# A change to a kernel

A Trainium2 kernel in raw Bass. Each change is traced through the code before it is run; then its result is given, and at the end why.

## The inputs

From the reference program:

~~~python
D_MODEL = 1024
BATCH = 1
SEQ = 256
DEPTH = 2
N_MIXERS = 2
N_ATTN_LAYERS = (DEPTH + 1) // 2
N_POOL_LAYERS = DEPTH // 2
N_HEADS = 16
QK_NOPE_DIM = 64
QK_ROPE_DIM = 32
V_HEAD_DIM = 64
Q_LORA_RANK = 256
KV_LORA_RANK = 128
ROPE_THETA = 10000.0
Q_BLOCK = 128
POOL_WINDOWS = (2, 4, 8, 16)
N_POOL_GROUPS = 4
POOL_GROUP_DIM = D_MODEL // N_POOL_GROUPS
N_EXPERT_GROUPS = 8
EXPERTS_PER_GROUP = 8
N_EXPERTS = N_EXPERT_GROUPS * EXPERTS_PER_GROUP
TOP_K_IN_GROUP = 2
D_EXPERT = 256
EXPERT_BLOCK = 128
DEEPNORM_ALPHA = (2 * DEPTH) ** 0.25
DEEPNORM_BETA = (8 * DEPTH) ** -0.25
LN_EPS = 1e-5
RMS_EPS = 1e-6
N_MEM = 256
EPS = 1e-6
NEG_INF = -1e30
DIFF_HEADS = 8
DIFF_QK_DIM = 64
DIFF_V_DIM = 2 * DIFF_QK_DIM
DIFF_QK_WIDTH = 2 * DIFF_HEADS * DIFF_QK_DIM
DIFF_WIDTH = DIFF_HEADS * DIFF_V_DIM
DIL_GROUPS = ((128, 1), (512, 4), (2048, 16))
N_DIL_GROUPS = len(DIL_GROUPS)
DIL_HEADS = 4
DIL_HEAD_DIM = 128
DIL_WIDTH = DIL_HEADS * DIL_HEAD_DIM
MEM_HEADS = 4
def setup_inputs(seed=0):
    out = dict(first_inputs(seed))
    for name, value in second_inputs(seed + 1).items():
        if name != "x":
            out[name + "_2"] = value
    return out
def setup_inputs(seed=0):
    import zlib
    import numpy as np
    out = dict(_drawn_inputs(seed))
    spreads = {}
    factors = {'mla_q_norm': 8.0,
     'mla_kv_norm': 8.0,
     'moe_b_grp': 8.0,
     'moe_b_exp': 8.0,
     'g_norm_2': 4.153,
     'diff_lambda_2': 2.995,
     'g_mem_2': 8.0,
     'g_final_2': 2.835}
    for name, (base, spread) in spreads.items():
        noise = np.random.default_rng([zlib.crc32(name.encode()), seed]).standard_normal(out[name].shape)
        drawn = base * np.exp(spread * noise) if base else spread * noise
        out[name] = __import__('jax').numpy.asarray(drawn.astype(out[name].dtype))
    for name, factor in factors.items():
        out[name] = (out[name] * factor).astype(out[name].dtype)
    return out
~~~

## The kernel

This version passes the check below. Parts that the changes do not touch are left out, as marked.

~~~python
from contextlib import ExitStack
import concourse.bass as bass
import numpy as np
from concourse import mybir
F32 = mybir.dt.float32
I32 = mybir.dt.int32
ALU = mybir.AluOpType
ACT = mybir.ActivationFunctionType
X = mybir.AxisListType.X
P = 128
T = 256
TT = T // P
D = 1024
KD = D // P
# ... lines 15 to 17 left out
QL, KVL, ROPE, NOPE, VD, NH = 256, 128, 32, 64, 64, 16
# ... lines 19 to 25 left out
NG, EG = 8, 8
NE = NG * EG
FE = 256
# ... lines 29 to 31 left out
GROUPS = NE // EB
UPW = 2 * KD * FE
DNW = FE // P * D
UPS, DNS = 5, 8
RINGW = 24576
WINDOWS = (2, 4, 8, 16)
PG = D // len(WINDOWS)
# ... lines 39 to 41 left out
MH = 4
CW = 512
CHUNK = KD * CW
# ... lines 45 to 49 left out
    half, exact = BUCKETS // 2, BUCKETS // 4
# ... lines 51 to 84 left out
TILES = dict(diff=KD, dil=LH, mem=MH, merged=KD)
# ... lines 86 to 90 left out
    for _, job, after in PLAN:
# ... lines 92 to 103 left out
    before = (p[:, None] < p[None, :]) * 1.0
# ... lines 105 to 119 left out
    return small.astype(np.float32), band.reshape(P, -1).astype(np.float32)
PI_A = 6.28125
PI_B = float(np.float32(np.round((TWO_PI - PI_A) * 2.0 ** 22) / 2.0 ** 22))
PI_C = float(np.float32(TWO_PI - PI_A - PI_B))
def build(nc, a, out):
    ctx = ExitStack()
    with ctx:
        def sb(name, words, dt=F32):
            return ctx.enter_context(nc.sbuf_tensor(name, [P, words], dt))
        sems = {}
        def sem(name):
            if name not in sems:
                sems[name] = ctx.enter_context(nc.semaphore(name))
            return sems[name]
        ps = ctx.enter_context(nc.psum_tensor("ps", [P, 8, 512], F32))
        ring = sb("ring", RINGW)
        x_tm = sb("x_tm", TT * D)[:, :].rearrange("p (t d) -> p t d", t=TT)
        xT = sb("xT", KD * T)[:, :].rearrange("p (k t) -> p k t", k=KD)
        consts = sb("consts", 3 * P + SL + 8 + SWEEPS + SW + RH)
        AW = 21888
        arena = sb("arena", AW)
        nsw_i = sb("nsw_i", 4, I32)
        pos_i = sb("pos_i", TT, I32)
        tiny = sb("tiny", 640)
        gap_rows = sb("gap_rows", GAPS)
        o = 0
        views = []
        for w in (P, P, P, SL, 8, SWEEPS, SW, RH):
            views.append(consts[:, o:o + w])
            o += w
        ident, before, ones, place, falling, sweep_floor, causal, freq = views
        def carve(buf, start, *dims):
            n = int(np.prod(dims))
            v = buf[:, start:start + n]
            if len(dims) == 2:
                v = v.rearrange("p (a b) -> p a b", a=dims[0])
            if len(dims) == 3:
                v = v.rearrange("p (a b c) -> p a b c", a=dims[0], b=dims[1])
            return v
        def places(buf, start, end, *sizes):
            got, at = [], start
            for dims in sizes:
                got.append(carve(buf, at, *dims))
                at += int(np.prod(dims))
            assert at <= end, (at, end)
            return got
        def over(ap, axis, n):
            s = list(ap.shape)
            s.insert(axis, n)
            return ap.unsqueeze(axis).to_broadcast(s)
        win, wuq, wukv, qtm, kT, v_tm, lat, cT, S, PT, qg, kvg = places(
            arena, 0, AW, (KD, LAT), (TT, NH * QH), (2 * NH * NOPE,), (TT, NH + 1, QH), (NH, T), (TT, D), (TT, LAT),
            (3, T), (3, SW), (2, SW), (QL,), (KVL,))
        o_T = carve(arena, TT * D, KD, T)
        gain = carve(arena, 2 * TT * D, D)
        shift = carve(arena, 2 * TT * D + D, D)
        wo, qT = places(ring, 3 * UPW, RINGW, (KD, D), (NH, T))
        DN0 = AW - (DNS - 2) * DNW
        up_slots = [ring[:, s * UPW:(s + 1) * UPW] for s in range(UPS)]
# ... lines 179 to 186 stand in the diff
        (Pm, CT, C, wr, br, lg, E1, E2, A, rank, Gt, tmp) = places(
            arena, 2 * TT * D + 2 * D, DN0, (2, TT * P), (TT * P,), (T,), (KD, NG + NE), (NG + NE,), (TT, NG + NE),
            (TT, NE), (TT, NE), (TT, NE), (TT, NE), (TT, NE), (TT, NE))
        xs = xT.rearrange("p k t -> p (k t)").rearrange("p (b k s) -> p b k s", b=2, k=KD)
        _tiny = [0]
        def tiny_at(*dims):
            v = carve(tiny, _tiny[0], *dims)
            _tiny[0] += int(np.prod(dims))
            assert _tiny[0] <= 640
            return v
        ssq = tiny_at(3 * TT)
        ang = tiny_at(TT, RH)
        kk = tiny_at(2, TT * RH)
        rr = tiny_at(2, TT * RH)
        cs = tiny_at(2, TT * RH)
        posf = tiny_at(TT)
        nmx = tiny_at(3, TT)
        den = tiny_at(3, TT)
        rden = tiny_at(3, TT)
        gmax, gx, gs, m1, m2, tx, rat, dn, g1, g2 = [tiny_at(TT) for _ in range(10)]
        geq, goh, es, eeq, o1, o2 = [tiny_at(TT, 8) for _ in range(6)]
        cmax = tiny_at(1)
        swf = tiny_at(SWEEPS)
# ... lines 210 to 216 stand in the diff
        x_kp = x_tm.rearrange("p t (k q) -> p t k q", k=KD)
        x_qk = x_tm.rearrange("p t (k q) -> p t q k", k=KD)
        goh_e = tiny_at(TT, 8)
        vare, rt, rt2 = [tiny_at(3 * TT) for _ in range(3)]
        rope_tmp = carve(arena, 0, 4, (NH + 1) * RH)
# ... lines 222 to 231 stand in the diff
        tail = CRINGS * CHUNK
        bias, mkT, mv = places(ring, tail, RINGW, (LG * LH, TT * T), (MH, T), (TT, MH * HD))
        ZB = KD * D + 0
        dqk, dv, dgt, lqk, lv, lgt, S3, PT3 = places(
            arena, 0, AW, (2 * KD, T), (TT, D), (TT, D), (2 * LG * LH, T), (TT, LG * LH * HD), (TT, LH * HD),
            (LG, TT * T), (LG, TT * T))
        oaT, mqT, mgt = places(arena, 0, 4096, (KD, T), (MH, T), (TT, MH * HD))
        gates = carve(arena, 4096, TT, D)
        merged = dgt
        h_tm, g_x, x_sq = places(arena, 12288, AW - 3072, (TT, D), (D,), (2 * TT, CW))
        obT, omT, mergedT = places(arena, 8192, 8192 + 6144, (LH, T), (MH, T), (KD, T))
        gate_of = dict(diff=dgt, dil=lgt, mem=mgt)
        turned_of = dict(diff=oaT, dil=obT, mem=omT, merged=mergedT)
        flat_S, flat_PT = (b.rearrange("p a b -> p (a b)") for b in (S, PT))
        lam_in = carve(flat_S, 0, DEPTH * 4, DQ)
        lam_prod = carve(flat_S, DEPTH * 4 * DQ, DEPTH * 2, DQ)
        lam_dot, lam_exp = tiny_at(DEPTH, 2), tiny_at(DEPTH, 2)
        lam_neg, lam_rest = tiny_at(DEPTH), tiny_at(DEPTH)
        _tiny[0] = 0
        ssq4 = tiny_at(2 * TT)
        rms = tiny_at(TT)
        ssq16 = tiny_at(DH, TT)
        nmx3, den3, rden3 = tiny_at(4), tiny_at(4), tiny_at(4)
        vare3, rt3, rt4 = tiny_at(16), tiny_at(16), tiny_at(16)
        assert _tiny[0] <= 320
        bias_mask, bias_onehot = gap_rows[:, :], flat_PT[:, 0:GAPS]
        rel_sb = flat_PT[:, GAPS:GAPS + BIASES]
        gap_bias = nc.dram_tensor("gap_bias", (BIASES, P, GAPS), F32).ap()
        memT_dram = nc.dram_tensor("memT_dram", (P, KD * T), F32).ap()
        mk_dram = nc.dram_tensor("mk_dram", (DEPTH, P, MH * T), F32).ap()
        mv_dram = nc.dram_tensor("mv_dram", (DEPTH, P, TT * MH * HD), F32).ap()
        block = ctx.enter_context(nc.Block())
        class Chain:
            def __init__(self, eng, name, base=0):
                self.eng, self.sem, self.n, self.base = eng, sem(name), 0, base
            def __call__(self, ins):
                self.n += 1
                ins.then_inc(self.sem, 1)
                self.eng.wait_ge(self.sem, self.base + self.n)
        def products(l, n):
            return l * NHALF + n
        def turns(l, what):
            return 2 + l * NTURN + TURN0[what]
        def wait_taken(eng, l, chunk):
            for n in (AT[chunk, HALVES[chunk] - 1], AT[chunk, HALVES[chunk] - 2]):
                eng.wait_ge(sem(f"bank_taken{n % 2}"), l * (NHALF // 2) + n // 2 + 2)
        def chunk_source(l, chunk):
            name, c = chunk
            cols = slice(c * CW, (c + 1) * CW)
            if name == "w_in":
                return a["w_in"][l, :, cols].rearrange("(p k) n -> p k n", k=KD)
            if name in ("br_diff", "w_out"):
                return a[name if name == "w_out" else "w_" + name][l, :, cols].rearrange("(k p) n -> p k n", p=P)
            return a["w_" + name][l].rearrange("(k p) n -> p k n", p=P)
        def sp_second(sp, uses):
            for l in range(DEPTH):
                for i, (chunk, _, _) in enumerate(PLAN):
# ... lines 289 to 294 left out
                    else:
                        sp.wait_ge(sem("up"), uses * NE + (NE - CRINGS + 1 + i))
# ... lines 297 to 300 left out
        def pe_second(pe):
# ... lines 302 to 361 left out
            def product(l, i, half, k0=0, k1=KD):
# ... lines 363 to 375 left out
                elif name in ("br_dil", "br_mem"):
                    x_, w = (obT if name == "br_dil" else omT), cslots_wide[s]
                    t, cc = half // 2, half % 2
                    for k in range(KD // 2):
                        m = nc.tensor.matmul(bank, x_[:, k, t * P:(t + 1) * P], w[:, k, cc * CW:(cc + 1) * CW],
# ... lines 381 to 439 left out
        def act_second(act):
# ... lines 441 to 453 left out
            def squares(l, t):
                for c in range(2):
                    j = 2 * t + c
                    act.wait_ge(sem("x_new"), 2 * TT * l + j + 1)
                    nc.scalar.activation(x_sq[:, j, :], x_tm[:, t, c * CW:(c + 1) * CW], ACT.Square,
# ... lines 459 to 476 left out
            def take(l, i, half):
# ... lines 478 to 486 left out
                elif c < 6:
                    nc.scalar.copy(dv[:, half, (c - 4) * CW:(c - 3) * CW], bank).then_inc(taken, 1)
# ... lines 489 to 491 left out
                elif 14 <= c < 17:
                    nc.scalar.copy(lv[:, half, (c - 14) * CW:(c - 13) * CW], bank).then_inc(taken, 1)
                elif c == 18:
                    nc.scalar.copy(mqT[:, 2 * half:2 * half + 2, :], two).then_inc(taken, 1)
                elif c >= 20:
                    if c in (22, 24) and half == 0:
                        wait_taken(act, l, chunk_of(*{22: ("br_diff", 1), 24: ("br_dil", 0)}[c]))
                    nc.scalar.activation(gates[:, half, (c % 2) * CW:(c % 2 + 1) * CW], bank, ACT.Tanh,
                                         scale=0.5).then_inc(taken, 1)
                else:
                    g = dgt[:, half, (c - 6) * CW:(c - 5) * CW] if c < 8 else (lgt if c == 17 else mgt)[:, half, :]
# ... lines 503 to 566 left out
        def dve_second(v):
            ch = Chain(v, "dve_chain2")
            def norm_x(l, t):
# ... lines 570 to 572 left out
                ch(nc.vector.tensor_scalar(vare3[:, rms_at(t)], rms[:, rms_at(t)], 1.0 / D, 1e-6, ALU.mult, ALU.add))
# ... lines 574 to 581 left out
            for l in range(DEPTH):
# ... lines 583 to 644 left out
                def take(i, half):
                    (name, c), n = PLAN[i][0], AT[i, half]
                    bank, taken = ps[:, n % 2, :], sem(f"bank_taken{n % 2}")
                    if name == "w_in" and c in (6, 7, 17, 19):
                        gate_n[0] += 1
                        v.wait_ge(sem("tanh_ready"), l * 8 + gate_n[0])
                        g = dgt[:, half, (c - 6) * CW:(c - 5) * CW] if c < 8 else (lgt if c == 17 else mgt)[:, half, :]
                        ch(nc.vector.scalar_tensor_tensor(g, g, 1.0, bank, ALU.add, ALU.mult))
                        v.sem_inc(taken, 1)
                    elif name.startswith("br_"):
                        if name == "br_diff":
                            t, cols = half, slice(c * CW, (c + 1) * CW)
# ... lines 657 to 659 left out
                        else:
                            t, cols = half // 2, slice((half % 2) * CW, (half % 2 + 1) * CW)
# ... lines 662 to 674 left out
                    elif name == "w_out":
                        v.wait_ge(sem("bank_full"), products(l, n + 1))
                        part = x_tm[:, half, c * CW:(c + 1) * CW]
# ... lines 678 to 693 left out
        def pool_second(pool):
            def load_gain(src):
                pool.dma_start(g_x, src.partition_broadcast(P)).then_inc(sem("g_in"), 16)
            def load_mem(l):
                pool.dma_start(mkT, mk_dram[l].rearrange("p (h t) -> p h t", h=MH)).then_inc(sem("mkv_in"), 16)
# ... lines 699 to 721 left out
        def load_up(sp, layer, e):
            w, got = up_slots[up_slot(layer, e)], sem(f"up_in{up_slot(layer, e)}")
            n1 = KD * FE
            sp.dma_start(w[:, 0:n1], a["moe_w1"][layer, e].rearrange("(p k) f -> p (k f)", k=KD)).then_inc(got, 16)
            sp.dma_start(w[:, n1:], a["moe_w3"][layer, e].rearrange("(p k) f -> p (k f)", k=KD)).then_inc(got, 16)
        def load_down(sp, layer, e):
            w, got = dn_slots[dn_slot(layer, e)], sem(f"dn_in{dn_slot(layer, e)}")
            sp.dma_start(w,
                         a["moe_w2"][layer, e].rearrange("(p k) f -> p (k f)", p=P)).then_inc(got, 16)
# ... lines 731 to 735 left out
            for c0, src_ in ((0, a["moe_b_grp"]), (NG, a["moe_b_exp"])):
                sp.dma_start(br[:, c0:c0 + src_.shape[1]], src_[layer].partition_broadcast(P)).then_inc(
                    sem("route_in"), 16)
        def load_ln(sp, layer, half, g_, s_):
            for dst, src in ((g_, a["ln_g"]), (s_, a["ln_b"])):
                sp.dma_start(dst, src[layer, half].partition_broadcast(P)).then_inc(sem(f"ln_in{2 * layer + half}"), 16)
        def load_experts(sp, layer, i):
            for e in range(UPS, NE):
                sp.wait_ge(sem("up"), i * NE + e - UPS + 1)
                load_up(sp, layer, e)
                if e >= DNS:
                    sp.wait_ge(sem("down"), i * (2 * GROUPS) + 2 * ((e - DNS) // EB + 1))
                    load_down(sp, layer, e)
        def load_again(sp, layer, i):
            for e in range(NE):
                sp.wait_ge(sem("up"), i * NE + (max(u for u in range(NE) if u % UPS == e % UPS) + 1 - NE
                                                        if e < UPS else e - UPS + 1))
                load_up(sp, layer, e)
                sp.wait_ge(sem("down"), i * (2 * GROUPS) + (
                    2 * (max(u for u in range(NE) if u % DNS == e % DNS) // EB + 1 - GROUPS) if e < DNS
                    else 2 * ((e - DNS) // EB + 1)))
                load_down(sp, layer, e)
        def load_mem_w(sp, layer, c):
            w = (mk_w, mv_w)[c][layer]
            sp.dma_start(w, a["w_mem_kv"][layer, :, c * CW:(c + 1) * CW].rearrange("(p k) n -> p k n", k=KD)).then_inc(
                sem(f"mkv_w{c}"), 16)
        @block.sync
        def _(sp):
            x_rows = a["x"][0].rearrange("(t p) d -> p t d", p=P)
            sp.dma_start(ident, a["small"][:, 0:P]).then_inc(sem("ident_in"), 16)
            sp.dma_start(x_tm[:, 0, :], x_rows[:, 0, :]).then_inc(sem("x0_in"), 16)
            sp.dma_start(win, a["mla_w_in"][0].rearrange("(p k) n -> p k n", k=KD)).then_inc(sem("win_in"), 16)
            sp.dma_start(x_tm[:, 1, :], x_rows[:, 1, :]).then_inc(sem("x1_in"), 16)
            sp.dma_start(pos_i[:, :], a["positions"][0].rearrange("(t p) -> p t", p=P),
                         allow_slow_non_contiguous=True).then_inc(sem("pos_in"), 16)
            sp.dma_start(consts[:, P:], a["small"][:, P:]).then_inc(sem("const_in"), 16)
            sp.dma_start(mem_tm, a["mem"][0].rearrange("(t p) d -> p t d", p=P)).then_inc(sem("mem_in"), 16)
            sp.dma_start(qg, a["mla_q_norm"][0].partition_broadcast(P)).then_inc(sem("norm_in"), 16)
            sp.dma_start(kvg, a["mla_kv_norm"][0].partition_broadcast(P)).then_inc(sem("norm_in"), 16)
            sp.dma_start(wuq, a["mla_w_uq"][0].rearrange("(k p) n -> p k n", p=P)).then_inc(sem("wuq_in"), 16)
            sp.dma_start(rel_sb[0:BUCKETS, :], a["rel_bias"]).then_inc(sem("gap_in"), 16)
            sp.dma_start(bias_mask, a["gap_consts"][:, 0:GAPS]).then_inc(sem("gap_in"), 16)
            sp.dma_start(bias_onehot, a["gap_consts"][:, GAPS:]).then_inc(sem("gap_in"), 16)
            sp.dma_start(gm, a["g_mem"].rearrange("l (p k) -> p l k", k=KD), allow_slow_non_contiguous=True).then_inc(
                sem("gm_in"), 16)
            sp.dma_start(wukv, a["mla_w_ukv"][0]).then_inc(sem("wukv_in"), 16)
            sp.dma_start(lam_in.rearrange("p a b -> p (a b)"),
                         a["diff_lambda"].rearrange("l a d -> (l a d)").partition_broadcast(P)).then_inc(sem("lam_in"), 16)
            load_mem_w(sp, 0, 0)
            sp.dma_start(wo, a["mla_w_o"][0].rearrange("(k p) n -> p k n", p=P)).then_inc(sem("wo_in"), 16)
            load_mem_w(sp, 0, 1)
            sp.wait_ge(sem("q_ps"), 8)
            load_ln(sp, 0, 0, gain, shift)
# ... lines 789 to 807 stand in the diff
            sp.wait_ge(sem("routed"), 1)
            nsw = sp.value_load(nsw_i[0:1, 0:1], min_val=1, max_val=SWEEPS)
            with sp.If(nsw > 1):
                with sp.Fori(1, nsw) as i:
                    load_again(sp, 0, i)
            with sp.Else():
                sp.nop()
            pw, pband, pb, psc = pool_places
            done = sp.value_load(nsw_i[0:1, 3:4], min_val=0, max_val=SWEEPS - 1)
            sp.wait_ge(sem("up"), done * NE + NE - 4)
            sp.dma_start(pband, a["band"]).then_inc(sem("pool_in"), 16)
            sp.dma_start(pw, a["pool_w"][0].rearrange("g (k p) n -> p g k n", p=P)).then_inc(sem("pool_in"), 16)
            sp.wait_ge(sem("up"), done * NE + NE - 1)
            load_mem_w(sp, 1, 0)
            load_mem_w(sp, 1, 1)
            sp.wait_ge(sem("up"), done * NE + NE)
            sp.wait_ge(sem("memT_out"), 16)
            sp.dma_start(memT_of[1], memT_dram.rearrange("p (k t) -> p k t", k=KD)).then_inc(sem("memT_in"), 16)
            load_up(sp, 1, 0)
            sp.wait_ge(sem("down"), done * (2 * GROUPS) + 2 * GROUPS - 2)
            for dst_, src_ in ((pb, a["pool_b"]), (psc, a["pool_scale"])):
                sp.dma_start(dst_, src_[0].partition_broadcast(P)).then_inc(sem("pool_in"), 16)
            load_ln(sp, 1, 0, pool_gain, pool_shift)
            sp.wait_ge(sem("down"), nsw * (2 * GROUPS))
            for e in range(6):
                load_down(sp, 1, e)
            sp.wait_ge(sem("mkv_ps"), 6)
            load_up(sp, 1, 1)
            sp.wait_ge(sem("ln_done"), 2)
            load_ln(sp, 1, 1, gain, shift)
            sp.wait_ge(sem("ln_done"), 3)
            load_up(sp, 1, 4)
            load_down(sp, 1, 6)
            load_down(sp, 1, 7)
            sp.wait_ge(sem("mkv_ps"), 8)
            load_up(sp, 1, 2)
            sp.wait_ge(sem("mk_out"), 32)
            load_up(sp, 1, 3)
            load_experts(sp, 1, nsw)
            sp.wait_ge(sem("routed"), 2)
            more = sp.value_load(nsw_i[0:1, 1:2], min_val=1, max_val=SWEEPS)
            with sp.If(more > 1):
                with sp.Fori(nsw + 1, nsw + more) as i:
                    load_again(sp, 1, i)
            with sp.Else():
                sp.nop()
            sp_second(sp, done + more)
            for t in range(TT):
                sp.wait_ge(sem("normed"), TT * DEPTH + t + 1)
                sp.dma_start(out[0, t * P:(t + 1) * P, :], x_tm[:, t, :]).then_inc(sem(f"out_done{t}"), 16)
            for t in range(TT):
                sp.wait_ge(sem(f"out_done{t}"), 16)
        def mem_keys(pe, layer, half, bank, n0=0, n1=2 * KD):
            if half == 0 and n0 == 0:
                pe.wait_ge(sem("mkv_w0"), 16 * (layer + 1))
            for n in range(n0, n1):
                u, k = n // KD, n % KD
                f = 2 * half + u
                i = nc.tensor.matmul(ps[:, bank, u * T:(u + 1) * T], mk_w[layer][:, k, f * P:(f + 1) * P],
                                     memT_of[layer][:, k, :], start=(k == 0), stop=(k == KD - 1))
            if n1 == 2 * KD:
                i.then_inc(sem("mkv_ps"), 1)
        def mem_values(pe, layer, half, bank, k0=0, k1=KD):
            if half == 0 and k0 == 0:
                pe.wait_ge(sem("mkv_w1"), 16 * (layer + 1))
            for k in range(k0, k1):
                i = nc.tensor.matmul(ps[:, bank, :], memT_of[layer][:, k, half * P:(half + 1) * P],
                                     mv_w[layer][:, k, :], start=(k == 0), stop=(k == KD - 1))
            if k1 == KD:
                i.then_inc(sem("mkv_ps"), 1)
# ... lines 878 to 884 left out
        def pe_experts(pe, layer):
            up_uses = [len([e for e in range(NE) if up_slot(layer, e) == s]) for s in range(UPS)]
            dn_uses = [len([e for e in range(NE) if dn_slot(layer, e) == s]) for s in range(DNS)]
# ... lines 888 to 897 left out
            def up(i, g, s):
# ... lines 899 to 906 left out
                w = up_slots[slot]
# ... lines 908 to 913 left out
                m.then_inc(sem("up"), 1)
# ... lines 915 to 926 left out
            def down(i, g):
# ... lines 928 to 933 left out
                for h in range(2):
                    for k in range(FE // P):
                        for s in range(EB):
                            w = dn_slots[dn_slot(layer, EB * g + s)]
                            m = nc.tensor.matmul(ps[SL * s:SL * s + SL, 5 + h, :], hT[:, s, k * SL:(k + 1) * SL],
                                                 w[:, k * D + h * 512:k * D + h * 512 + 512], start=(k == 0),
# ... lines 940 to 968 left out
        def pe_logits(pe, layer, t):
# ... lines 970 to 972 left out
            for k in range(KD):
                i = nc.tensor.matmul(ps[:, 0, t * 128:t * 128 + NG + NE], xT[:, k, t * P:(t + 1) * P], wr[:, k, :],
                                     start=(k == 0), stop=(k == KD - 1))
            i.then_inc(sem("logits"), 1)
        def pe_ranks(pe, layer):
            pe.wait_ge(sem("A_ready"), layer + 1)
            for t in range(TT):
                if t:
                    nc.tensor.matmul(ps[:, 1, t * NE:(t + 1) * NE], ones, A[:, 0, :], start=True, stop=False)
                i = nc.tensor.matmul(ps[:, 1, t * NE:(t + 1) * NE], before, A[:, t, :], start=(t == 0), stop=True)
            i.then_inc(sem("ranked"), 1)
            for t in range(TT):
                i = nc.tensor.matmul(ps[:, 2, 0:NE], ones, A[:, t, :], start=(t == 0), stop=(t == 1))
            i.then_inc(sem("counted"), 1)
        @block.tensor
        def _(pe):
# ... lines 989 to 1042 left out
            for t in range(TT):
                i = nc.tensor.transpose(ps[0:QH, 7, t * P:(t + 1) * P], qtm[:, t, NH, :], ident)
            i.then_inc(sem("kr_ps"), 1)
            def turn_mem(c):
                for u in range(2):
                    for t in range(TT):
                        i = nc.tensor.transpose(ps[:, 4 + c % 3, u * T + t * P:u * T + (t + 1) * P],
                                                mem_tm[:, t, 2 * c + u::KD], ident)
# ... lines 1051 to 1063 left out
                turn_mem(c)
            for c in range(2):
                keys(c)
            pe.wait_ge(sem("memT_taken"), 1)
            turn_mem(3)
            for c in range(2, 8):
                keys(c)
            for c in range(8):
                if c == 3:
                    pe.wait_ge(sem("kr_ready"), 4)
                elif c < 3:
                    pe.wait_ge(sem("memT_taken"), (4, 2, 3)[c])
                else:
                    pe.wait_ge(sem(f"qT_ready{c % 2}"), (c - 4) // 2 + 1)
                for u in range(2):
                    h = 2 * c + u
                    for t in range(TT):
                        i = nc.tensor.transpose(ps[0:QH, 4 + c % 4, u * T + t * P:u * T + (t + 1) * P],
                                                qtm[:, t, h, :], ident)
                i.then_inc(sem("qT_ps"), 1)
            pe.wait_ge(sem("k_ready"), 8)
            def scores(h):
                c = h // 2
                pe.wait_ge(sem(f"qT_ready{c % 2}"), c // 2 + 1)
                pe.wait_ge(sem("kr_ready"), h // 4 + 1)
                if h >= 2:
                    pe.wait_ge(sem("s_ready"), h - 1)
                nc.tensor.matmul(ps[:, h % 2, 0:P], qT[0:QH, h, 0:P], kT[0:QH, h, 0:P], start=True, stop=True)
                nc.tensor.matmul(ps[:, h % 2, P:SW], qT[0:QH, h, P:T], kT[0:QH, h, :], start=True,
                                 stop=True).then_inc(sem("s_ps"), 1)
            def turn(h):
                pe.wait_ge(sem("p_normed"), h + 1)
                if h >= 2:
                    pe.wait_ge(sem("pT_ready"), h - 1)
                for b in range(3):
                    i = nc.tensor.transpose(ps[:, 2 + h % 2, b * P:(b + 1) * P], S[:, h % 3, b * P:(b + 1) * P], ident)
                i.then_inc(sem("pT_ps"), 1)
            def values(h):
                pe.wait_ge(sem("pT_ready"), h + 1)
                if h % 2 == 0 and h >= 4:
                    pe.wait_ge(sem("o_ready"), h // 2 - 1)
                rows = slice(VD * (h % 2), VD * (h % 2) + VD)
                bank = 4 + h // 2 % 2
                nc.tensor.matmul(ps[rows, bank, 0:T], v_tm[:, 0, h * VD:(h + 1) * VD], PT[:, h % 2, 0:T],
                                 start=True, stop=False, skip_group_check=True)
                nc.tensor.matmul(ps[rows, bank, P:T], v_tm[:, 1, h * VD:(h + 1) * VD], PT[:, h % 2, T:SW],
                                 start=False, stop=True, skip_group_check=True).then_inc(sem("o_ps"), 1)
            scores(0)
            scores(1)
            pe.wait_ge(sem("memT0_ready"), 1)
            for h in range(NH + 1):
                if h + 2 < NH:
                    scores(h + 2)
# ... lines 1117 to 1130 stand in the diff
                    for k in range(KD):
                        if t == n == 0:
                            pe.wait_ge(sem("o_ready"), k + 1)
                        i = nc.tensor.matmul(ps[:, 2 * t + n, :], o_T[:, k, t * P:(t + 1) * P],
                                             wo[:, k, n * 512:(n + 1) * 512], start=(k == 0), stop=(k == KD - 1))
                    i.then_inc(sem("f_ps"), 1)
                    if (t, n) == (1, 0):
# ... lines 1138 to 1144 stand in the diff
            mem_values(pe, 0, 0, 5, 0, 2)
            pe_logits(pe, 0, 1)
            mem_values(pe, 0, 0, 5, 2)
            mem_values(pe, 0, 1, 6, 0, 1)
            pe_ranks(pe, 0)
            mem_values(pe, 0, 1, 6, 1)
            pe_experts(pe, 0)
            pe.wait_ge(sem("memT_in"), 16)
            for half in range(2):
                mem_keys(pe, 1, half, half)
            pw, pband, pb, psc = pool_places
            pe.wait_ge(sem("pool_in"), 64)
            pe.wait_ge(sem("mkv_taken"), 6)
            for t in range(TT):
                pe.wait_ge(sem("ln_part"), 3 + t)
                for c in range(4):
                    for u in range(2):
                        k = 2 * c + u
                        i = nc.tensor.matmul(ps[:, k, 0:T], x_tm[:, t, k * P:(k + 1) * P],
                                             pband[:, (c * TT + t) * T:(c * TT + t + 1) * T],
                                             start=(t == 0), stop=(t == 1))
                    if t:
                        i.then_inc(sem("pool_ps"), 1)
            for t in range(TT):
                for n in range(2):
                    pe.wait_ge(sem("pool_ready"), 2 * n + 2)
                    for u in range(2):
                        g = 2 * n + u
                        for k in range(2):
                            i = nc.tensor.matmul(ps[:, 2 * t + n, u * PG:(u + 1) * PG],
                                                 xT[:, 2 * g + k, t * P:(t + 1) * P], pw[:, 2 * g + k, :],
                                                 start=(k == 0), stop=(k == 1))
                    i.then_inc(sem("f_ps"), 1)
            pe.wait_ge(sem("pool_ready"), 4)
            mem_values(pe, 1, 0, 6)
            pe.wait_ge(sem("ln_part"), 5)
            transpose_x(pe, 2, 0)
            pe_logits(pe, 1, 0)
            pe.wait_ge(sem("ln_part"), 6)
            pe.wait_ge(sem("mkv_taken"), 7)
            transpose_x(pe, 2, 1)
            mem_values(pe, 1, 1, 5, 0, 2)
            pe_logits(pe, 1, 1)
            mem_values(pe, 1, 1, 5, 2)
            pe_ranks(pe, 1)
            pe_experts(pe, 1)
            pe.sem_inc(sem("o_full2"), 1)
            pe_second(pe)
        def act_experts(act, layer):
            def take_x(i, g):
                if g >= 2:
                    act.wait_ge(sem("up"), i * NE + EB * (g - 1))
                for h in range(2):
# ... lines 1198 to 1201 left out
            def take_up(i, g):
                act.wait_ge(sem("up"), i * NE + EB * (g + 1))
# ... lines 1204 to 1234 left out
        def take_mem(act, layer, n, bank):
            act.wait_ge(sem("mkv_ps"), 4 * layer + n + 1)
            if n < 2:
                nc.scalar.copy(mk_new[layer][:, 2 * n:2 * n + 2, :],
# ... lines 1239 to 1259 left out
        def _(act):
# ... lines 1261 to 1272 left out
            for t in range(TT):
                i = nc.scalar.activation(mem_sq[:, t, :], mem_tm[:, t, :], ACT.Square, accum_out=ssq[:, t:t + 1])
# ... lines 1275 to 1293 left out
            for c in range(0, 8, 2):
                act.wait_ge(sem("qT_ps"), c + 1)
                nc.scalar.copy(qT[0:QH, 2 * c:2 * c + 2, :],
# ... lines 1297 to 1312 left out
            for h in range(NH):
                if h + 1 < NH:
# ... lines 1315 to 1318 left out
            take_o(NH // 2 - 1)
# ... lines 1320 to 1403 left out
        def dve_route(v, ch, layer):
            v.wait_ge(sem("route_in"), 64 * (layer + 1))
            v.wait_ge(sem("logits"), TT * (layer + 1))
            both = ps[:, 0, 0:2 * P].rearrange("p (t c) -> p t c", t=TT)[:, :, 0:NG + NE]
# ... lines 1408 to 1431 left out
            ch(nc.vector.tensor_tensor(Gt, E1, over(g1, 2, NE), ALU.mult))
            ch(nc.vector.tensor_tensor(tmp, E2, over(g2, 2, NE), ALU.mult))
            ch(nc.vector.tensor_tensor(Gt, Gt, tmp, ALU.add))
            v.wait_ge(sem("ranked"), layer + 1)
            ch(nc.vector.scalar_tensor_tensor(rank, ps[:, 1, 0:TT * NE].rearrange("p (t e) -> p t e", t=TT), 1.0, A,
# ... lines 1437 to 1439 left out
            ch(nc.vector.tensor_reduce(cmax[0:1, :], ps[0:1, 2, 0:NE], X, ALU.max))
# ... lines 1441 to 1495 left out
        def _(v):
# ... lines 1497 to 1513 left out
            ch(nc.vector.memset(qtm[:, :, NH, 0:NOPE], 0.0))
            def norm_latent(t):
                ch(nc.vector.tensor_copy(qtm[:, t, NH, NOPE:], ps[:, t, QL + KVL:LAT]))
# ... lines 1517 to 1521 left out
            ch(nc.vector.tensor_scalar(vare[:, 0:2], ssq[:, 0:2], 1.0 / D, 1e-6, ALU.mult, ALU.add))
# ... lines 1523 to 1529 left out
            for t in range(TT):
                ch(nc.vector.tensor_scalar(mem_tm[:, t, :], mem_tm[:, t, :], ssq[:, t:t + 1], None, ALU.mult))
# ... lines 1532 to 1541 left out
            H1 = NH + 1
            for t in range(TT):
                for c in range(4):
                    m = 4 * t + c
                    v.wait_ge(sem("q_ps"), m + 1)
                    nc.vector.tensor_copy(qtm[:, t, 4 * c:4 * c + 4, :],
                                          ps[:, 4 + m % 4, 0:4 * QH].rearrange("p (a b) -> p a b", a=4)).then_inc(
                        sem("q_ready"), 1)
                v.wait_ge(sem("q_ready"), 4 * t + 4)
                v.wait_ge(sem("cs"), 1)
                x1, x2 = qtm[:, t, :, NOPE:NOPE + RH], qtm[:, t, :, NOPE + RH:]
                sn = over(cs[:, 0, t * RH:(t + 1) * RH], 1, H1)
                co = over(cs[:, 1, t * RH:(t + 1) * RH], 1, H1)
                f = [rope_tmp[:, i, :].rearrange("p (h r) -> p h r", h=H1) for i in range(4)]
                ch(nc.vector.tensor_tensor(f[0], x1, co, ALU.mult))
                ch(nc.vector.tensor_tensor(f[1], x2, sn, ALU.mult))
                ch(nc.vector.tensor_tensor(f[2], x2, co, ALU.mult))
                ch(nc.vector.tensor_tensor(f[3], x1, sn, ALU.mult))
                ch(nc.vector.tensor_tensor(x1, f[0], f[1], ALU.subtract))
                ch(nc.vector.tensor_tensor(x2, f[2], f[3], ALU.add))
                v.sem_inc(sem("roped"), 1)
            dve_lambda_dots(v, ch)
            for c in range(4):
                v.wait_ge(sem("memT_ps"), c + 1)
                nc.vector.tensor_copy(memT[:, 2 * c:2 * c + 2, :],
                                      ps[:, 4 + c % 3, :].rearrange("p (a b) -> p a b", a=2)).then_inc(
                    sem("memT_taken"), 1)
            v.wait_ge(sem("kr_ps"), 1)
            for c in range(4):
                nc.vector.tensor_copy(kT[NOPE:QH, 4 * c:4 * c + 4, :], over(ps[NOPE:QH, 7, 0:T], 1, 4)).then_inc(
                    sem("kr_ready"), 1)
            for c in range(1, 8, 2):
                v.wait_ge(sem("qT_ps"), c + 1)
                nc.vector.tensor_copy(qT[0:QH, 2 * c:2 * c + 2, :],
                                      ps[0:QH, 4 + c % 4, :].rearrange("p (a b) -> p a b", a=2)).then_inc(
                    sem("qT_ready1"), 1)
            dve_lambda(v, ch)
            def mask(h):
                v.wait_ge(sem("s_ps"), h + 1)
                if h >= 3:
                    v.wait_ge(sem("pT_ps"), h - 2)
                nc.vector.scalar_tensor_tensor(S[:, h % 3, :], ps[:, h % 2, 0:SW], MLA_SCALE, causal, ALU.mult,
                                               ALU.add).then_inc(sem("s_ready"), 1)
                v.wait_ge(sem("s_ready"), h + 1)
                nc.vector.tensor_reduce(nmx[:, h % 3, 0:1], S[:, h % 3, 0:P], X, ALU.max, negate=True)
                nc.vector.tensor_reduce(nmx[:, h % 3, 1:2], S[:, h % 3, P:SW], X, ALU.max, negate=True).then_inc(
                    sem("max_ready"), 1)
            def norm_p(h):
                v.wait_ge(sem("p_ready"), h + 1)
                ch(nc.vector.reciprocal(rden[:, h % 3, :], den[:, h % 3, :]))
                for t, part in enumerate((S[:, h % 3, 0:P], S[:, h % 3, P:SW])):
                    i = nc.vector.tensor_scalar(part, part, rden[:, h % 3, t:t + 1], None, ALU.mult)
                i.then_inc(sem("p_normed"), 1)
# ... lines 1595 to 1603 stand in the diff
            layer_norm(v, ch, 1, gain, shift)
            layer_norm(v, ch, 2, pool_gain, pool_shift)
            dve_route(v, ch, 1)
            dve_experts(v, 1)
            layer_norm(v, ch, 3, gain, shift)
            v.sem_inc(sem("s_taken2"), 1)
            v.sem_inc(sem("o_taken2"), 1)
            dve_second(v)
        @block.gpsimd
        def _(pool):
            pool.wait_ge(sem("gm_in"), 16)
            pool.wait_ge(sem("memT_taken"), 4)
            nc.gpsimd.tensor_tensor(memT_of[0], memT, over(gm[:, 0, :], 2, T), ALU.mult).then_inc(sem("memT0_ready"), 1)
            pool.wait_ge(sem("memT0_ready"), 1)
            nc.gpsimd.tensor_tensor(memT, memT, over(gm[:, 1, :], 2, T), ALU.mult).then_inc(sem("memT1_ready"), 1)
            pool.wait_ge(sem("memT1_ready"), 1)
            pool.dma_start(memT_dram.rearrange("p (k t) -> p k t", k=KD), memT).then_inc(sem("memT_out"), 16)
            pool.wait_ge(sem("gap_ready"), 1)
            pool.dma_start(gap_bias, over(bias_mask[0:BIASES, :], 1, P)).then_inc(sem("gap_out"), 16)
            for layer in range(DEPTH):
                pool.wait_ge(sem("mkv_taken"), 4 * layer + 2)
                pool.dma_start(mk_dram[layer].rearrange("p (h t) -> p h t", h=MH), mk_new[layer]).then_inc(
                    sem("mk_out"), 16)
                pool.wait_ge(sem("mkv_taken"), 4 * layer + 4)
                pool.dma_start(mv_dram[layer].rearrange("p (t n) -> p t n", t=TT), mv_new).then_inc(
                    sem("mv_out"), 16)
            pool.wait_ge(sem("ln_done"), 4)
            pool.wait_ge(sem("gap_out"), 16)
            pool.wait_ge(sem("mk_out"), 16 * DEPTH)
            pool.wait_ge(sem("mv_out"), 16 * DEPTH)
            pool_second(pool)
_INS = ['x', 'positions', 'ln_g', 'ln_b', 'mla_w_in', 'mla_q_norm', 'mla_w_uq', 'mla_kv_norm', 'mla_w_ukv', 'mla_w_o',
        'pool_w', 'pool_b', 'pool_scale', 'moe_w_grp', 'moe_b_grp', 'moe_w_exp', 'moe_b_exp', 'moe_w1', 'moe_w3',
        'moe_w2']
_INS2 = ['mem', 'g_norm', 'w_in', 'diff_lambda', 'w_mem_kv', 'g_mem', 'w_br_diff', 'w_br_dil', 'w_br_mem', 'w_out',
         'rel_bias', 'g_final']
def kernel(**inputs):
    import numpy as _np
    import concourse.bacc as _bacc
    from concourse import mybir as _mybir
    from concourse.bass_utils import run_bass_kernel_spmd as _run
    nc = _bacc.Bacc("TRN2", target_bir_lowering=False, num_devices=1)
    arrays, args = {}, {}
    def give(name, a):
        a = _np.ascontiguousarray(a)
        arrays[f"in_{name}_dram"] = a
        args[name] = nc.dram_tensor(f"in_{name}_dram", a.shape, _mybir.dt.from_np(a.dtype), kind="ExternalInput").ap()
    for name in _INS:
        give(name, inputs[name])
    for name in _INS2:
        give(name, inputs[name + '_2'])
    give('gap_consts', bias_constants())
    small, band = shape_constants()
    give("small", small)
    give("band", band)
    res = nc.dram_tensor("out_0_dram", (1, T, D), _mybir.dt.float32, kind="ExternalOutput").ap()
# ... lines 1660 to 1662 left out
~~~

## The check

Each version is built for the chip and then run in the instruction-level simulator with its race detector on. The run must end, and the outputs must be finite and agree with the reference within bounds. A version can fail by a data race, a semaphore race, a deadlock, NaN or inf, wrong values, a read of memory that it has not written, or a refusal by the build. The simulator fills memory that was never written with NaN and refuses most reads of bytes that still belong to an earlier tile. The race detector takes semaphore waits and drains, with what follows from them, as order. Queue order serves between TensorE's matmuls and transposes, except in the row-tile case below; on another engine it does not order a compute instruction's write after an earlier compute instruction's read, whatever the distance. It also counts as data races, when nothing orders them, two engines on one PSUM bank and 32-partition quadrant, reads included; two matmuls from different row tiles of one tiling mode into one bank and quadrant; and two Pool instructions in which different Q7 cores both read or both write the same 16 partitions, the cores being counted from each operand's start partition. A wait on an engine's compute instruction covers its earlier compute instructions. Most reads of SBUF or PSUM bytes last written under another tensor's name are refused, padding included.

## Change 1, to the kernel above

~~~diff
--- before.py
+++ after.py
@@ -179,8 +179,9 @@
         dn_slots = [ring[:, UPS * UPW + s * DNW:UPS * UPW + (s + 1) * DNW] for s in range(2)]
         dn_slots += [arena[:, DN0 + s * DNW:DN0 + (s + 1) * DNW] for s in range(DNS - 2)]
         COMB = (7, 5, 6, 2)
+        UP0 = 3
         def up_slot(layer, e):
-            return (e + (NE + 1) * layer) % UPS
+            return (e + UP0 + (NE + 1) * layer) % UPS
         def dn_slot(layer, e):
             return (e + (NE + 2) * layer) % DNS
         acc, Y, hA, sg, hT = places(arena, 0, 2 * TT * D, (TT, D), (D,), (EB, P), (EB, 2 * SL), (EB, 2 * SL))
@@ -210,7 +211,7 @@
         nswf = tiny_at(4)
         stats = tiny_at(TT, 2 * 6)
         agg = tiny_at(TT, 2)
-        pool_slot, vec_slot, gain_slot = up_slots[NE % UPS], dn_slots[NE % DNS], dn_slots[(NE + 1) % DNS]
+        pool_slot, vec_slot, gain_slot = up_slots[(NE + UP0) % UPS], dn_slots[NE % DNS], dn_slots[(NE + 1) % DNS]
         pool_places = places(pool_slot, 0, UPW, (KD, PG), (len(WINDOWS) * TT * T,)) + places(vec_slot, 0, DNW, (D,), (D,))
         pool_gain, pool_shift = places(gain_slot, 0, DNW, (D,), (D,))
         pool_y = carve(arena, 0, TT, D)
@@ -222,10 +223,11 @@
         gm = tiny_at(DEPTH, KD)
         mem_tm, memT = places(ring, 2 * UPW, 3 * UPW, (TT, D), (KD, T))
         mem_sq, lat_sq = places(arena, 11712, 11712 + NH * T, (TT, D), (TT, QL + KVL))
-        memT_of = [carve(ring, 2 * UPW, KD, T), carve(ring, 3 * UPW, KD, T)]
-        mk_w = [carve(ring, 0, KD, CW), carve(ring, UPW, KD, CW)]
-        mv_w = [carve(ring, UPW, KD, CW), carve(ring, 2 * UPW, KD, CW)]
-        mk_new = [carve(ring, s * UPW + KD * T, MH, T) for s in (2, 3)]
+        K1, V1, M1 = [(UP0 + NE + 1 + n) % UPS * UPW for n in (1, 2, 3)]
+        memT_of = [carve(ring, 2 * UPW, KD, T), carve(ring, M1, KD, T)]
+        mk_w = [carve(ring, 0, KD, CW), carve(ring, K1, KD, CW)]
+        mv_w = [carve(ring, UPW, KD, CW), carve(ring, V1, KD, CW)]
+        mk_new = [carve(ring, s + KD * T, MH, T) for s in (2 * UPW, M1)]
         mv_new = carve(arena, 2 * D, TT, MH * HD)
         cslots = [carve(ring, s * CHUNK, KD, CW) for s in range(CRINGS)]
         cslots_wide = [carve(ring, s * CHUNK, KD // 2, D) for s in range(CRINGS)]
@@ -789,19 +791,21 @@
             sp.wait_ge(sem("k_ps"), 8)
             load_route(sp, 0)
             sp.wait_ge(sem("o_ps"), NH)
-            for e in range(DNS):
+            load_down(sp, 0, 0)
+            load_down(sp, 0, 1)
+            sp.wait_ge(sem("mkv_ps"), 2)
+            load_up(sp, 0, 2)
+            for e in range(2, DNS):
                 load_down(sp, 0, e)
             sp.wait_ge(sem("f_ps"), 4)
-            load_up(sp, 0, 3)
-            load_up(sp, 0, 4)
-            sp.wait_ge(sem("mkv_ps"), 2)
             load_up(sp, 0, 0)
+            load_up(sp, 0, 1)
             sp.wait_ge(sem("ln_done"), 1)
             load_ln(sp, 0, 1, gain, shift)
             sp.wait_ge(sem("mkv_ps"), 4)
-            load_up(sp, 0, 1)
+            load_up(sp, 0, 3)
             sp.wait_ge(sem("mk_out"), 16)
-            load_up(sp, 0, 2)
+            load_up(sp, 0, 4)
             sp.wait_ge(sem("A_ready"), 1)
             load_route(sp, 1)
             load_experts(sp, 0, 0)
@@ -1117,14 +1121,15 @@
                 if h < NH:
                     if h == 0:
                         pe.wait_ge(sem("qT_ready0"), 4)
-                    mem_keys(pe, 0, 0, 6, h, h + 1)
+                    if h == 8:
+                        pe.wait_ge(sem("qT_ready1"), 4)
+                    half = h // 8
+                    mem_keys(pe, 0, half, 6 + half, 2 * (h % 8), 2 * (h % 8) + 1)
                     turn(h)
                 if h >= 1:
                     values(h - 1)
-                if 8 <= h < NH:
-                    if h == 8:
-                        pe.wait_ge(sem("qT_ready1"), 4)
-                    mem_keys(pe, 0, 1, 7, h - 8, h - 7)
+                if h < NH:
+                    mem_keys(pe, 0, half, 6 + half, 2 * (h % 8) + 1, 2 * (h % 8) + 2)
             pe.wait_ge(sem("wo_in"), 16)
             for t in range(TT):
                 for n in range(2):
@@ -1138,7 +1143,6 @@
                         pe.wait_ge(sem("ln_part"), 1)
                         transpose_x(pe, 1, 0)
             pe_logits(pe, 0, 0)
-            mem_keys(pe, 0, 1, 7, KD)
             pe.wait_ge(sem("ln_part"), 2)
             pe.wait_ge(sem("mkv_taken"), 2)
             transpose_x(pe, 1, 1)
@@ -1595,9 +1599,9 @@
             mask(0)
             mask(1)
             for h in range(NH):
+                norm_p(h)
                 if h + 2 < NH:
                     mask(h + 2)
-                norm_p(h)
             layer_norm(v, ch, 0, gain, shift)
             dve_route(v, ch, 0)
             dve_experts(v, 0)
~~~

### Trace

1. The diff, hunk by hunk.
   - `UP0 = 3` enters `up_slot`, so expert e uses another of the five 4096-word ring slots.
   - `pool_slot` moves to `(NE + UP0) % UPS`.
   - `K1, V1, M1` place `mk_w[1]`, `mv_w[1]`, `memT_of[1]` and `mk_new[1]`.
   - SP startup: the order of the layer 0 `load_up` and `load_down` calls, with waits on `mkv_ps`, `f_ps`, `mk_out`.
   - PE attention loop: `mem_keys` for half 0 then half 1, in banks 6 and 7, two products per head, with the `qT_ready1` wait.
   - PE: the trailing `mem_keys(pe, 0, 1, 7, KD)` goes.
   - DVE: `norm_p(h)` comes before `mask(h + 2)`.

2. Slot numbers. `UPW` = 2·8·256 = 4096, so the ring holds slots 0 to 4 (words 0 to 20480) and two 2048-word down slots up to 24576. Layer 0: e0→3, e1→4, e2→0, e3→1, e4→2, and at the end e59→2, e60→3, e61→4, e62→0, e63→1. Layer 1 adds 65, a multiple of 5, so the map is the same. The old map had e59→4, e60→0, e61→1, e62→2, e63→3.

3. Layer 0 startup. Is any slot loaded while still read? `wo` covers 12288 to 20480, slots 3 and 4; e0 and e1 go there after `f_ps` 4. `mk_w[0]` is slot 0; e2 goes there after `mkv_ps` 2, which both key halves have passed. `mv_w[0]` is slot 1; e3 follows `mkv_ps` 4. `memT_of[0]` and `mk_new[0]` are slot 2; e4 follows `mkv_ps` 4 and `mk_out` 16. `load_down` 0 and 1 overwrite `qT` after `o_ps` 16, behind every scores matmul. `mkv_ps` 2 comes from PE head 15, which needs no down load, so SP cannot block PE there. Closed.

4. PE loop. Head 0: n = 0, then 1, bank 6. Head 7: n = 14, then 15, and `n1 == 2 * KD` increments `mkv_ps` to 1. Head 8: half 1, bank 7, n = 0 and 1. Head 15 ends at 16 and gives 2. All 16 products of each half are issued once, in k order, so `start` and `stop` fall on k = 0 and 7. At h = 16 `half` is not used. Does bank 7 still hold unread `qT` transposes at h = 8? `pe.wait_ge(sem("qT_ready1"), 4)` stands before it, and DVE reaches 4 before any mask. Its `kr_ps` contents were copied earlier on DVE too. Removing the trailing call loses nothing. `mem_values` into bank 6 still follows `mkv_taken` 2. Whether ACT's `mk_new[0]` copy waits for `memT_out` is in lines left out; the diff alters no such wait.

5. DVE order. Can `norm_p(h)` before `mask(h + 2)` deadlock? `norm_p(0)` needs `p_ready` 1, hence `max_ready` from `mask(0)`, which is already issued. The printed ACT loop looks ahead only by `h + 1`, and `mask(h+1)` was issued in iteration h-1. `mask(2)` needs `s_ps` 3, from `scores(2)` placed before `turn(0)`. Middle trip h = 7: `mask(9)` needs `pT_ps` 7, from `turn(6)`, which needs only `norm_p(6)`. Last masks: h = 13 issues `mask(15)`. S, `nmx` and `den` rotate over three slots and their earlier readers are still awaited. Closed.

6. Layer change. `pool_slot` = slot 2, last used by e59; `pband` and `pw` wait for `up` at `done * NE + NE - 4` = 60 in the pass. K1 = 69 % 5 = 4 (e61) and V1 = 70 % 5 = 0 (e62); both wait for 63. M1 = 71 % 5 = 1 (e63) waits for 64. `load_up(1,0)` takes slot 3, free since e60. `load_up(1,1)` takes slot 4 after `mkv_ps` 6, `load_up(1,4)` takes slot 2 after `ln_done` 3, `load_up(1,2)` takes slot 0 after `mkv_ps` 8, and `load_up(1,3)` takes slot 1 after `mk_out` 32. `load_again` tests residues of e, which a constant shift keeps. All close.

7. After layer 1 the ring is reused by `cslots`, at `s * CHUNK` with `CHUNK` = 8·512 = 4096, the same boundaries as the up slots. SP's wait for the first chunks is `sp.wait_ge(sem("up"), uses * NE + (NE - CRINGS + 1 + i))`. Nothing in the diff touches either. What is `CRINGS`? `lv` takes chunks 14 to 16, 3·512 = 1536 columns, so LG·LH = 12 at head width 128. `bias` is then 12·512 = 6144 words, `mkT` 1024 and `mv` 1024, 8192 in all. The `places` limit at 24576 allows at most `CRINGS` = 4, which fills it exactly. Four fits the formula: waits 61, 62, 63, 64 were the old release points of slots 0, 1, 2, 3.

8. Which chunk goes to which slot? The slot expression is in lines left out. With four distinct slots, the old version needed chunk i in a slot released no later than 61 + i, while slot s was released at 61 + s. Chunk 0 could use only slot 0, chunk 1 then only slot 1, and so on. The mapping is the identity.

9. The new releases are slot 0 at 63 (e62), slot 1 at 64 (e63), slot 2 at 60, slot 3 at 61. Chunk 0 writes words 0 to 4096 once `up` reaches `uses * NE` + 61, which covers e60. Expert 62's matmuls in slot 0 come after it on PE, reading `w = up_slots[slot]`, and post the count only at 63. Chunk 1 writes slot 1 at 62 while expert 63 needs it until 64.

10. Does another wait on SP cover this? The last ones of `load_experts` are `up` ≥ i·64 + 59 and a `down` count of 2·((63-8)//4+1) = 28, with `EB` = 4. In `load_again` e = 63 gives the same. `routed` 2 precedes the experts' products. None reaches expert 62. SP has also not waited for e62's own weight DMA into slot 0, so two DMAs write the same bytes unordered; the Trainium skill's DMA page says that two DMAs on one queue are not ordered and only the completion semaphore orders them. The bias, `mkT` and `mv` loads of Pool come after `ln_done` 4 and stay clear.

11. Weighing. Layer 0, the pool stage and the DVE swap hold. The certain fault is the handover to the second program: chunk 0's DMA against expert 62's weights in slot 0, then chunk 1 against expert 63 in slot 1. No semaphore orders them on any schedule, so the race detector should report it before outputs are compared. Wrong values would be only a later symptom. The remaining doubt is the unseen slot expression and any unseen wait beside it.

Verdict before the run: it fails with a data race (chance of passing: 6 in 100).

### Result

The version failed with a data race.

~~~text
RaceCondition: Single-core race (core 0)
WRITE(ring) without proper synchronization with prior op WRITE(ring) that updates up_in0 to 816, but this WRITE only waited on up_in0 >= 800. Both are SDMA packets (numbered per (queue, engine) ring, over the whole run, in the order their producers registered them): prior is packets on HWDGE queue of SP (qSPDynamicHW) engines 0,1,2,3,4,5,6,7,8,9,10,11,12,13,14,15 (#420 on engine 0); current is packets on HWDGE queue of SP (qSPDynamicHW) engines 0,1,2,3,4,5,6,7,8,9,10,11,12,13,14,15 (#426 on engine 0): same ring (engine 0), but no packet from #420 up to (not including) #426 carries DMB or WB, a [cut]
Prior Instruction I-1390 :  SP DMACopy wait:S[up]>=R[SP_tmp_1387] out=[dt.float32@ring_set:[[24576, 128], [1, 2048]]] in=[dt.float32@in_moe_w1_dram_set+33030144:[[2048, 128], [1, 2048]]] queue=qSPDynamicHW mode=Copy oob_is_err=True cce_op=AluOpType.bypass single_packet=False ant_dge_precooked=True  update:S[up_in0]+=16
Current Instruction I-1914 :  SP DMACopy wait:S[up]>=R[SP_tmp_1911] out=[dt.float32@ring_set:[[24576, 128], [512, 8], [1, 512]]] in=[dt.float32@in_w_in_dram_set+2048:[[13312, 1024], [1, 1], [1, 512]]] queue=qSPDynamicHW mode=Copy oob_is_err=True cce_op=AluOpType.bypass single_packet=False ant_dge_precooked=False  update:S[chunk_in0]+=16
~~~

## Trying a fix

Steps 9 and 10 found it. I-1390 loads `moe_w1` row 33030144 / 262144 = 126, layer 1 expert 62, raising `up_in0` to 816; I-1914 writes `ring` offset 0, raising `chunk_in0`. The message is cut. `UP0` moved the releases; the chunk wait must follow `up_slot`.

~~~diff
--- before.py
+++ after.py
@@ -296,5 +296,5 @@
                         sp.wait_ge(sem("bank_full"), products(l - 1, AT[j, HALVES[j] - 1] + 1))
                     else:
-                        sp.wait_ge(sem("up"), uses * NE + (NE - CRINGS + 1 + i))
+                        sp.wait_ge(sem("up"), uses * NE + max(e for e in range(NE) if up_slot(DEPTH - 1, e) == i) + 1)
                     dst = cslots_wide[s] if chunk[0] in ("br_dil", "br_mem") else cslots[s]
                     sp.dma_start(dst, chunk_source(l, chunk)).then_inc(sem(f"chunk_in{s}"), 16)
~~~

The waits for chunks 0 to 3 become 63, 64, 60 and 61 above `uses * NE`, each the count after the last expert of that slot. That orders the expert's reads, and through them its weight DMAs, before the chunk. The expert products need no chunk, so waiting for 63 and 64 should not deadlock. The slot is likely `i` itself, as the old counts and the message agree. Values after this point, never checked in the failed run, remain the main risk. Chance of passing: 90 in 100.

The patched version passed the check.

The run confirms that the patched waits pass the check, outputs included; the patched version was not run on a chip. The patch cures the fault: each ring slot's chunk now waits for that slot's last expert, with `up_slot` and the rest of the change kept. Chunks 2 and 3, whose slots are free at 60 and 61, still queue on SP behind the waits for 63 and 64. That chunk `i` uses slot `i` was called likely from left-out lines.

## Why change 1 failed

Before a ring slot is reused, its last load must have landed and its last reader must be done. The message shows the first half of that rule, and the Trainium skill's DMA page agrees that a shared queue does not order two DMAs' writes. The old map put experts 60 to 63 in slots 0 to 3, which the fixed counts matched. A chip is exposed too: the chunk may land before expert 62's matmuls read slot 0. No chip run shows this.

The trace in hindsight. Steps 9 and 10 decided it. Step 5 is false where `turn(6)` "needs only `norm_p(6)`": it also waits for `pT_ready` 5, which does not alter the finding. Steps 7 and 8 rested on the unprinted `CRINGS` and slot expression. The message settles slot 0; that its load is the first chunk is likely. The second fault named, chunk 1 against expert 63 in slot 1, was not run alone; the patched version waits for 64 there.

To carry over. When a change rotates which ring slot each item uses, recompute the last item in every slot and compare it with every later reuse whose wait counts items by a fixed formula, including stages that the diff does not touch.
